# A change to a kernel

A Trainium2 kernel in raw Bass. Each change is traced through the code before it is run; then its result is given, and at the end why.

## The inputs

From the reference program:

~~~python
D_MODEL = 1024
BATCH = 1
SEQ = 1024
DEPTH = 1
CHUNK = 64
Q_BLOCK = 128
SPARSE_Q_BLOCK = 64
D_MIX = D_MODEL
A_HEADS = 4
A_QK_DIM = 64
A_V_DIM = 2 * A_QK_DIM
A_WIDTH = A_HEADS * A_V_DIM
A_QK_WIDTH = A_HEADS * 2 * A_QK_DIM
B_HEADS = 8
B_HEAD_DIM = 64
B_WIDTH = B_HEADS * B_HEAD_DIM
IDX_HEADS = 4
IDX_DIM = 64
TOPK_MAX = 256
N_BUCKETS = 32
MAX_DISTANCE = 128
N_BIAS_HEADS = A_HEADS + B_HEADS
EPS = 1e-6
SPLIT_SIZES = (A_QK_WIDTH, A_QK_WIDTH, A_WIDTH, A_WIDTH,
               B_WIDTH, B_WIDTH, B_WIDTH, B_WIDTH,
               IDX_HEADS * IDX_DIM, IDX_DIM, IDX_HEADS)
D_IN_PROJ = sum(SPLIT_SIZES)
kernel_name = "hybrid_diffattn_dsa_streaming_block"
_drawn_inputs = setup_inputs
def setup_inputs(seed: int = 0) -> dict:
    key = jax.random.key(seed)
    ks = jax.random.split(key, 12)
    f32 = jnp.float32
    x = jax.random.normal(ks[0], (BATCH, SEQ, D_MODEL), f32)
    norm_w = 1.0 + 0.01 * jax.random.normal(ks[1], (DEPTH, D_MODEL), f32)
    w_in = jax.random.normal(ks[2], (DEPTH, D_MODEL, D_IN_PROJ), f32) * D_MODEL ** -0.5
    w_out = jax.random.normal(ks[3], (DEPTH, D_MIX, D_MODEL), f32) * D_MIX ** -0.5
    lambda_q1 = 0.1 * jax.random.normal(ks[4], (DEPTH, A_QK_DIM), f32)
    lambda_k1 = 0.1 * jax.random.normal(ks[5], (DEPTH, A_QK_DIM), f32)
    lambda_q2 = 0.1 * jax.random.normal(ks[6], (DEPTH, A_QK_DIM), f32)
    lambda_k2 = 0.1 * jax.random.normal(ks[7], (DEPTH, A_QK_DIM), f32)
    subln_w = 1.0 + 0.01 * jax.random.normal(ks[8], (DEPTH, A_V_DIM), f32)
    rel_bias = 0.5 * jax.random.normal(ks[9], (N_BUCKETS, N_BIAS_HEADS), f32)
    final_norm_w = 1.0 + 0.01 * jax.random.normal(ks[10], (D_MODEL,), f32)
    return {"x": x, "norm_w": norm_w, "w_in": w_in, "w_out": w_out,
            "lambda_q1": lambda_q1, "lambda_k1": lambda_k1,
            "lambda_q2": lambda_q2, "lambda_k2": lambda_k2,
            "subln_w": subln_w, "rel_bias": rel_bias, "final_norm_w": final_norm_w}
def setup_inputs(seed=0):
    import zlib
    import numpy as np
    out = dict(_drawn_inputs(seed))
    spreads = {}
    factors = {'norm_w': 6.452,
     'lambda_k1': 5.597,
     'lambda_q2': 5.953,
     'subln_w': 8.0,
     'final_norm_w': 5.843}
    for name, (base, spread) in spreads.items():
        noise = np.random.default_rng([zlib.crc32(name.encode()), seed]).standard_normal(out[name].shape)
        drawn = base * np.exp(spread * noise) if base else spread * noise
        out[name] = __import__('jax').numpy.asarray(drawn.astype(out[name].dtype))
    for name, factor in factors.items():
        out[name] = (out[name] * factor).astype(out[name].dtype)
    return out
~~~

## The kernel

This version passes the check below. Parts that the changes do not touch are left out, as marked.

~~~python
import math
import concourse.bass as bass
import numpy as np
from concourse import mybir
SEQ, D_MODEL = 1024, 1024
P = 128
CHUNK = 64
TILES = SEQ // P
DB = D_MODEL // P
WIDTH = 512
HALF = 512
HEAD = 64
BLOCKS = WIDTH // P
A_HEADS, B_HEADS = 4, 8
IDX_HEADS = 4
IDX_COL = 8 * WIDTH
IDX_COLS = IDX_HEADS * HEAD + HEAD + IDX_HEADS
TOPK = 256
SEL0 = TOPK // P
BUCKETS, MAX_DISTANCE = 32, 128
EPS = 1e-6
LAMBDA_INIT = 0.8 - 0.6 * math.exp(0.0)
QK_SCALE = HEAD ** -0.5
IDX_SCALE = IDX_HEADS ** -0.5 * HEAD ** -0.5
MASKED = 1e30
UNSEEN = -3e38
# ... lines 27 to 29 left out
RELS = 3 * P
BAND = 2 * P
SW = 3
# ... lines 33 to 46 left out
def build(nc, x, norm_w, w_in, w_out, lambda_q1, lambda_k1, lambda_q2, lambda_k2, subln_w,
# ... lines 48 to 51 left out
    def place(name, shape, dt, at=None):
        size = int(np.prod(shape[1:])) * (2 if dt == bf16 else 4)
        if at is None:
            at = top[0]
            top[0] += (size + 31) // 32 * 32
        return nc.alloc_sbuf_tensor_at(name, shape, dt, offset=at), at
    big_hi, big_hi_at = place("big_hi", [P, DB, SEQ], f32r)
    big_lo, big_lo_at = place("big_lo", [P, DB, SEQ], f32r)
# ... lines 60 to 66 stand in the diff
    for i in range(SEL0, TILES):
        score_off[i] = total
        total += P * (i + 1)
    score, _ = place("score", [P, max(total, TILES * WIDTH)], f32)
    mixB, _ = place("mixB", [P, TILES, WIDTH], f32, at=score_at)
    mask, mask_at = place("mask", [P, total], bf16)
    bias, bias_at = place("bias", [P, A_HEADS + B_HEADS, BAND], f32)
    w_raw, w_raw_at = place("w_raw", [P, SW, WIDTH], f32)
    probs, probs_at = place("probs", [P, 4, SEQ], f32)
    w_hi, w_hi_at = place("w_hi", [P, SW, WIDTH], f32r)
    w_lo, _ = place("w_lo", [P, SW, WIDTH], f32r)
    ident, _ = place("ident", [P, P], f32)
    identb, _ = place("identb", [P, P], bf16)
    subln, _ = place("subln", [P, P], f32)
    o_tmp, o_tmp_at = place("o_tmp", [P, 4, P], f32)
    sq_junk, _ = place("sq_junk", [P, P], bf16)
    nw, _ = place("nw", [P, DB], f32)
    probs_x, probs_x_at = place("probs_x", [P, 1, SEQ], f32)
    iw, _ = place("iw", [P, TILES * IDX_HEADS], f32)
    small, _ = place("small", [P, 128], f32)
    top8, _ = place("top8", [P, TILES - SEL0, 8], f32)
# ... lines 88 to 90 left out
    qT_r, _ = place("qT_r", [P, BLOCKS, SEQ], f32r, at=qT_at)
    kT_r, _ = place("kT_r", [P, BLOCKS, SEQ], f32r, at=kT_at)
# ... lines 93 to 100 left out
    q_part, _ = place("q_part", [HEAD, HALF], f32r, at=o_tmp_at)
    biasA_hi, _ = place("biasA_hi", [P, A_HEADS, BAND], f32r)
    biasA_lo, _ = place("biasA_lo", [P, A_HEADS, BAND], f32r, at=bias_at)
    ident_r, _ = place("ident_r", [P, P], f32r)
    k1_low = [place(f"k1_zero_low{b}", [P, SEQ], f32r)[0] for b in range(2)]
    assert top[0] <= nc.sbuf_usable_end, (top[0], nc.sbuf_usable_end)
    w_tail, _ = place("w_tail", [P, 2, WIDTH], f32, at=w_hi_at + 2 * ROW)
# ... lines 108 to 113 stand in the diff
    relu, _ = place("relu", [P, 2, SEQ], f32, at=probs_at)
    table, _ = place("table", [BUCKETS, A_HEADS + B_HEADS], f32, at=probs_at)
    nw8, _ = place("nw8", [DB, P], f32, at=probs_at + 8192)
    sel, _ = place("sel", [BUCKETS, RELS], f32, at=probs_at + 64)
    band, _ = place("band", [A_HEADS + B_HEADS, RELS], f32, at=v_at + 12288)
    mx_hi, _ = place("mx_hi", [P, 2, DB, P], f32r, at=qT_at)
    mx_lo, _ = place("mx_lo", [P, 2, DB, P], f32r, at=qT_at + 8192)
    xres, _ = place("xres", [P, 2, D_MODEL], f32, at=kT_at)
    fw, _ = place("fw", [P, D_MODEL], f32, at=kT_at + 8192)
    y, _ = place("y", [P, 2, D_MODEL], f32, at=v_at)
    y_out, _ = place("y_out", [P, 2, D_MODEL], f32, at=v_at + 8192)
    y_junk, _ = place("y_junk", [P, D_MODEL], bf16, at=kT_at + 12288)
    rstd = small[:, 0:8]
    t_a = small[:, 8:10]
    warm = small[:, 126:127]
    ssx = small[:, 10:18]
# ... lines 130 to 139 left out
    varx = small[:, 118:126]
    from contextlib import ExitStack
    ctx = ExitStack()
    with ctx:
        def sem(name):
            return ctx.enter_context(nc.semaphore(name))
        psum = ctx.enter_context(nc.psum_tensor("psum", [P, 8 * HALF], f32))
        scratch = nc.dram_tensor("bias_scratch", [P * (A_HEADS + B_HEADS) * RELS], f32, kind="Internal")
        compact = nc.dram_tensor("bias_row", [(A_HEADS + B_HEADS) * RELS], f32, kind="Internal")
        def bank(n):
            return psum[:, n * HALF:(n + 1) * HALF]
        def pair(n):
            return psum[:, n * 2 * HALF:(n + 1) * 2 * HALF]
        x_loaded = [sem(f"x_loaded{t}") for t in range(TILES)]
        consts_loaded = sem("consts_loaded")
        table_loaded = sem("table_loaded")
        nw_loaded = sem("nw_loaded")
        nw_turned = sem("nw_turned")
        nw_moved = sem("nw_moved")
# ... lines 159 to 162 left out
        w_loaded = [sem(f"w_loaded{r}") for r in range(SW)]
# ... lines 164 to 168 left out
        x_var = sem("x_var")
        x_root = sem("x_root")
        x_rstd = sem("x_rstd")
        x_scaled = [sem("x_scaled_dve"), sem("x_scaled_pool")]
# ... lines 173 to 175 left out
        hT_lo = sem("hT_lo")
        lam_sums = sem("lam_sums")
        lam_exp = sem("lam_exp")
        band_ready = sem("band_ready")
        band_out = sem("band_out")
        w_hi_made = sem("w_hi_made")
        w_lo_made = sem("w_lo_made")
# ... lines 183 to 188 stand in the diff
        idx_ready = sem("idx_ready")
        idx_relu = sem("idx_relu")
        idx_added = sem("idx_added")
# ... lines 192 to 219 left out
        dve_own = sem("dve_own")
        pool_own = sem("pool_own")
        GROUPS = [(IDX_COL, IDX_COLS, "T")]
# ... lines 223 to 231 stand in the diff
        STEPS = BLOCKS * TILES
        def place_of(ph, s):
            return s // TILES, ORDER[ph][s % TILES]
# ... lines 235 to 250 left out
        S_BANKS, O_BANK, T_BANK = 5, 5, 6
        score_bank, bank_free = {}, {}
        last = [-1] * S_BANKS
        for u in range(4 * STEPS):
            need = 1 if place_of(u // (2 * STEPS), u // 2 % STEPS)[1] < HALF // P else 2
            first = min(range(S_BANKS - need + 1), key=lambda k: (max(last[k:k + need]), k))
# ... lines 257 to 262 left out
        for q in range(n):
            mover[q] = q % 2 if q >= quads_A else 0
            moves[q] = sum(mover[k] == mover[q] for k in range(q + 1))
        def wait_moved(q):
# ... lines 267 to 281 stand in the diff
        def units_before(ph, b):
            return 2 * (ph * STEPS + b * TILES)
        LATE = CHUNKS + 12
# ... lines 285 to 291 stand in the diff
                    sp.dma_start(table[:, :], rel_bias).then_inc(table_loaded, 16)
# ... lines 293 to 299 stand in the diff
                    src = w_in[0, d * P:(d + 1) * P, c0:c0 + cols]
                else:
                    d, half = divmod(n - CHUNKS, 2)
# ... lines 303 to 314 stand in the diff
            sp.wait_ge(band_stored, 16)
            sp.dma_start(bass.AP(scratch, 0, [[nh * RELS, P], [1, nh * RELS]]),
                         bass.AP(compact, 0, [[0, P], [1, nh * RELS]])).then_inc(band_stored, 16)
            sp.wait_ge(band_stored, 32)
            def load_bias(h):
                sp.dma_start(bias[:, h, :],
                             bass.AP(scratch, h * RELS + P - 1, [[nh * RELS - 1, P], [1, BAND]])
                             ).then_inc(bias_loaded, 16)
            def copy_keys(ph, b):
                _, k0, k1 = stacks[ph][b % 2]
# ... lines 325 to 330 stand in the diff
                load_chunk(n)
            for b in range(BLOCKS):
                copy_keys(0, b)
            sp.wait_ge(s_ready, units_before(0, BLOCKS - 1))
# ... lines 335 to 342 left out
            wait_chunk_used(sp, CHUNKS - 1)
# ... lines 344 to 353 left out
            sp.wait_ge(pv_done, quads_through(1, STEPS - 1))
            sp.dma_start(fw[:, :], final_norm_w.rearrange("(o n) -> o n", o=1).to_broadcast([P, D_MODEL])
                         ).then_inc(fw_loaded, 16)
            for t in range(TILES + 1):
                if t < TILES:
                    if t >= 2:
                        sp.wait_ge(y_summed, 2 * t - 2)
                    sp.dma_start(xres[:, t % 2, :], x[0, t * P:(t + 1) * P, :]
                                 ).then_inc(xres_loaded[t % 2], 16)
                if t >= 1:
                    for half in range(2):
                        cols = slice(half * HALF, (half + 1) * HALF)
                        sp.wait_ge(y_scaled, 2 * t + half - 1)
                        sp.dma_start(out[0, (t - 1) * P:t * P, cols], y_out[:, (t - 1) % 2, cols]
                                     ).then_inc(stored[(t - 1) % 2], 16)
            sp.wait_ge(stored[0], 16 * TILES)
            sp.wait_ge(stored[1], 16 * TILES)
        @block.gpsimd
        def _(pool):
            own = [0]
            def link(ins):
                own[0] += 1
                ins.then_inc(pool_own, 1)
                pool.wait_ge(pool_own, own[0])
            for tile in (ident, identb):
                link(pool.memset(tile[:, :], 0.0))
                pool.affine_select(out=tile[:, :], in_=tile[:, :], compare_op=ALU.not_equal, fill=1.0,
                                   base=0, pattern=[[-1, P]], channel_multiplier=1
# ... lines 382 to 394 stand in the diff
                                   ).then_inc(w_lo_made, 1)
            def rounded(out, src):
                return pool.tensor_scalar(out, src, 1.0, 0.0, ALU.mult, ALU.add)
            def rest(out, src, high):
                return pool.tensor_tensor(out, src, high.bitcast(f32), ALU.subtract)
# ... lines 400 to 426 left out
            def split_part(ph, b, j):
                if j == 0 and b == 1:
                    wait_chunk_used(pool, (A_GROUPS, B_GROUPS)[ph][-1] * DB + DB - 1)
# ... lines 430 to 432 left out
            def project_low(ph):
                last = (A_GROUPS, B_GROUPS)[ph][-1]
# ... lines 435 to 447 stand in the diff
            link(rounded(biasA_hi[:, :, :], bias[:, 0:A_HEADS, :]))
            rest(biasA_lo[:, :, :], bias[:, 0:A_HEADS, :], biasA_hi[:, :, :]).then_inc(biasA_split, 1)
# ... lines 450 to 452 left out
            for s in range(STEPS):
                b, i = place_of(0, s)
                g = mixA[:, i, b * P:(b + 1) * P]
                if s == 0:
                    pool.wait_ge(bank_moved, moved[B_GROUPS[0]])
                pool.wait_ge(o_moved, s + 1)
                pool.tensor_tensor(g, g, o_tmp[:, s % 4, :], ALU.mult).then_inc(o_gated, 1)
# ... lines 460 to 469 left out
            for n in range(B_GROUPS[0] * DB + 1, B_GROUPS[-1] * DB):
                low(n)
                if n in (B_GROUPS[1] * DB, B_GROUPS[1] * DB + 4, B_GROUPS[2] * DB, B_GROUPS[2] * DB + 4):
# ... lines 473 to 482 left out
                    for s in steps:
                        b, i = place_of(0, s)
                        g = mixA[:, i, b * P:(b + 1) * P]
                        pool.tensor_tensor(g, g, subln[:, :], ALU.mult).then_inc(mixA_done, 1)
            project_low(1)
            def w_out_parts(n):
                d, half = divmod(n - CHUNKS, 2)
                dst = slice(half * WIDTH, (half + 1) * WIDTH)
                pool.wait_ge(w_loaded[n % SW], 16 * (n // SW + 1))
                pool.tensor_scalar(big_hi[:, d, dst], w_staged(n), 1.0, 0.0, ALU.mult, ALU.add
                                   ).then_inc(wout_hi, 1)
                pool.wait_ge(wout_hi, n - CHUNKS + 1)
                pool.tensor_tensor(big_lo[:, d, dst], w_staged(n),
                                   big_hi[:, d, dst].bitcast(f32), ALU.subtract).then_inc(w_lo_made, 1)
            for b in range(1, BLOCKS):
                for j in range(4):
                    split_part(1, b, j)
# ... lines 500 to 506 stand in the diff
        @block.scalar
        def _(act):
            act.wait_ge(warm_made, 1)
            act.activation(warm, warm, ACT.Sqrt)
# ... lines 511 to 558 stand in the diff
                    elif g in (A_GROUPS[2], B_GROUPS[2]):
                        ins = act.activation(v[:, t, :], bank(t), ACT.Copy)
                    else:
                        if g == B_GROUPS[3] and t == 0:
                            act.wait_ge(mask_made, TILES - SEL0)
                        ins = act.activation((mixA if g == A_GROUPS[3] else mixB)[:, t, :], bank(t),
                                             ACT.Silu)
                    ins.then_inc(bank_moved, 1)
            def project(groups, last):
                for g in groups:
                    for d in range(DB):
                        if g * DB + d >= started[0]:
                            high(g * DB + d)
                        if d == 1 and g > groups[0]:
                            move(g - 1)
# ... lines 574 to 594 stand in the diff
            def exp(ph, s, m):
                length = P * (place_of(ph, s)[1] + 1)
# ... lines 597 to 651 left out
            for t in range(TILES + 1):
# ... lines 653 to 661 left out
                if t >= 1:
# ... lines 663 to 670 left out
                    act.activation(rstd[:, t - 1:t], varx[:, t - 1:t], ACT.Sqrt).then_inc(y_root, 1)
        @block.tensor
        def _(pe):
            pe.wait_ge(consts_made, 2)
# ... lines 675 to 710 stand in the diff
                            if t == O_BANK:
# ... lines 712 to 727 stand in the diff
                            hs = slice(t * P, (t + 1) * P)
                            o = bank(t)
                            passes = [(big_hi[:, d, hs], w_hi[:, r, :]), (big_hi[:, d, hs], w_lo[:, r, :]),
                                      (big_lo[:, d, hs], w_hi[:, r, :])]
                        for k, (a, b) in enumerate(passes):
                            ins = pe.matmul(o, a, b, start=(d == 0 and k == 0),
                                            stop=(d == DB - 1 and k == 2))
                        if d == DB - 1:
# ... lines 736 to 769 stand in the diff
                b, i = place_of(ph, s)
                length = P * (i + 1)
                u = (ph * STEPS + s) * 2 + m
                if ph == 1 and bank_free[u] < 2 * STEPS or bank_free[u] < 0:
                    end = score_bank[u] + (1 if length <= HALF else 2)
                    pe.wait_ge(bank_moved, moved[(A_GROUPS, B_GROUPS)[ph][-1]] + end)
# ... lines 776 to 787 left out
                if masked:
                    pe.wait_ge(mask_made, TILES - SEL0)
# ... lines 790 to 870 left out
            for t in range(TILES):
# ... lines 872 to 874 left out
                for half in range(2):
                    if t >= 2:
                        pe.wait_ge(y_summed, 2 * (t - 2) + half + 1)
                    cols = slice(half * HALF, (half + 1) * HALF)
# ... lines 879 to 885 stand in the diff
                    ins.then_inc(y_ready, 1)
        @block.vector
        def _(dve):
            own = [0]
            def link(ins):
                own[0] += 1
                ins.then_inc(dve_own, 1)
                dve.wait_ge(dve_own, own[0])
            def inverse_root(root, var, done, a):
                link(dve.reciprocal(root, root))
                link(dve.tensor_tensor(a, root, root, ALU.mult))
                link(dve.tensor_tensor(a, a, var, ALU.mult))
                link(dve.tensor_scalar(a, a, -0.5, 1.5, ALU.mult, ALU.add))
                ins = dve.tensor_tensor(root, root, a, ALU.mult)
                if done is None:
                    link(ins)
                else:
                    ins.then_inc(done, 1)
            nh = A_HEADS + B_HEADS
            def low_h(n):
# ... lines 906 to 964 stand in the diff
            dve.wait_ge(bias_loaded, 16 * A_HEADS)
            dve.memset(bias[0:CHUNK, 0:A_HEADS, BAND - CHUNK:BAND], MASKED).then_inc(bias_masked, 1)
            def select(rounds, first=SEL0, end=TILES):
                for _ in range(rounds):
                    for i in range(first, end):
                        sc = score[:, score_off[i]:score_off[i] + P * (i + 1)]
# ... lines 971 to 973 left out
                    for i in range(first, end):
                        sc = score[:, score_off[i]:score_off[i] + P * (i + 1)]
# ... lines 976 to 1073 left out
            def finishB(s):
# ... lines 1075 to 1078 left out
                for m in range(2):
                    g = mixB[:, i, b * P + m * HEAD:b * P + (m + 1) * HEAD]
                    ins = dve.scalar_tensor_tensor(out=g, in0=bank(O_BANK)[:, m * HEAD:(m + 1) * HEAD],
# ... lines 1082 to 1152 left out
        args.append(nc.dram_tensor(name, a.shape, f32, kind="ExternalInput").ap())
# ... lines 1154 to 1157 left out
~~~

## The check

Each version is built for the chip and then run in the instruction-level simulator with its race detector on. The run must end, and the outputs must be finite and agree with the reference within bounds. A version can fail by a data race, a semaphore race, a deadlock, NaN or inf, wrong values, a read of memory that it has not written, or a refusal by the build. The simulator fills memory that was never written with NaN and refuses most reads of bytes that still belong to an earlier tile.

## Change 1, to the kernel above

~~~diff
--- before.py
+++ after.py
@@ -60,7 +60,7 @@
     qT, qT_at = place("qT", [P, BLOCKS, SEQ], f32)
     kT, kT_at = place("kT", [P, BLOCKS, SEQ], f32)
     v, v_at = place("v", [P, TILES, WIDTH], f32)
-    mixA, _ = place("mixA", [P, TILES, WIDTH], f32)
+    mixA, mixA_at = place("mixA", [P, TILES, WIDTH], f32)
     score_at = top[0]
     score_off = {}
     total = 0
@@ -108,6 +108,8 @@
     lam4, _ = place("lam4", [P, 4, HEAD], f32, at=mask_at + 4096)
     xs, _ = place("xs", [P, TILES, D_MODEL], f32, at=qT_at)
     x_junk, _ = place("x_junk", [P, D_MODEL], bf16, at=probs_at + 12 * 1024)
+    widx_hi, _ = place("widx_hi", [P, DB, IDX_COLS], f32r, at=mixA_at)
+    widx_lo, _ = place("widx_lo", [P, DB, IDX_COLS], f32r, at=bias_at)
     iqT, _ = place("iqT", [P, 2, SEQ], f32, at=v_at)
     ikT, _ = place("ikT", [P, SEQ], f32, at=v_at + 8192)
     iwT, _ = place("iwT", [IDX_HEADS, SEQ], f32, at=mask_at)
@@ -183,6 +185,10 @@
         chunk_used = sem("chunk_used")
         bank_ready = sem("bank_ready")
         bank_moved = sem("bank_moved")
+        widx_hi_made = sem("widx_hi_made")
+        widx_lo_made = sem("widx_lo_made")
+        idx_moved = sem("idx_moved")
+        iwT_moved = sem("iwT_moved")
         ik_moved = sem("ik_moved")
         iw_ready = sem("iw_ready")
         iw_moved = sem("iw_moved")
@@ -223,9 +229,9 @@
         for g in range(2):
             for n in range(4):
                 GROUPS.append(((4 * g + n) * WIDTH, WIDTH, "T" if n < 2 else "N"))
-        banks = [6] + [8] * 8
-        before = [sum(banks[:g]) for g in range(10)]
-        moved = [0] + [n - 1 for n in before[1:]]
+        IDX_BANKS = ([0, 1, 2], [6, 7, 0])
+        before = [0] + [6 + 8 * g for g in range(9)]
+        moved = [0] + [n - 6 for n in before[1:]]
         A_GROUPS, B_GROUPS = range(1, 5), range(5, 9)
         CHUNKS = len(GROUPS) * DB
         ORDER = ([2, 4, 6, 7, 5, 3, 1, 0], [3, 5, 2, 0, 1, 4, 6, 7])
@@ -267,15 +273,27 @@
             nc.tensor.wait_ge(t_moved[mover[q]], moves[q])
         def quads_through(ph, s):
             return quads[ph, s][-1][0] + 1
-        def column_block(g, t):
-            c, half = divmod(t, 2)
-            return ((2, 0, 1)[c] if g == 0 else c), half
+        EARLY = 2 * IDX_HEADS
+        def idx_scores(n, c0, c1):
+            first = 1 + n % 2 if n < EARLY else 2 * (n % 4)
+            return psum[:, first * HALF + c0:first * HALF + c1]
+        def h_bank(n):
+            return bank(n if n < DB else 3 + n % DB % 3)
+        def idx_cols(half, c):
+            return slice(HALF // 2 if half == 0 and c < 2 else half * HALF, (half + 1) * HALF)
+        def column_block(t):
+            return divmod(t, 2)
         def wait_chunk_used(eng, n):
             g, d = divmod(n, DB)
             if d == DB - 1:
                 eng.wait_ge(bank_ready, before[g + 1])
             else:
-                eng.wait_ge(chunk_used, g * (DB - 1) + d + 1)
+                eng.wait_ge(chunk_used, (g - 1) * (DB - 1) + d + 1)
+        def wait_split(eng, n):
+            if n < DB:
+                eng.wait_ge(widx_lo_made, n + 1)
+            else:
+                eng.wait_ge(w_lo_made, n - DB + 1)
         def w_staged(n):
             r = n % SW
             return w_raw[:, r, :] if n < CHUNKS or r == 0 else w_tail[:, r - 1, :]
@@ -285,7 +303,7 @@
         block = ctx.enter_context(nc.Block())
         @block.sync
         def _(sp):
-            for t in range(TILES):
+            def load_x(t):
                 sp.dma_start(xs[:, t, :], x[0, t * P:(t + 1) * P, :]).then_inc(x_loaded[t], 16)
                 if t == 0:
                     sp.dma_start(nw8[:, :], norm_w.rearrange("o (c p) -> (o c) p", p=P)).then_inc(nw_loaded, 16)
@@ -293,7 +311,7 @@
                     sp.dma_start(sel[:, :], selector).then_inc(table_loaded, 16)
             def load_chunk(n):
                 if n >= SW:
-                    sp.wait_ge(w_lo_made, n - SW + 1)
+                    wait_split(sp, n - SW)
                 if n < CHUNKS:
                     c0, cols, _ = GROUPS[n // DB]
                     d = n % DB
@@ -303,12 +321,19 @@
                     cols = WIDTH
                     src = w_out[0, d * P:(d + 1) * P, half * WIDTH:(half + 1) * WIDTH]
                 sp.dma_start(w_staged(n)[:, 0:cols], src).then_inc(w_loaded[n % SW], 16)
-            for n in range(DB + SW):
+            for t in range(TILES):
+                load_x(t)
+                if t == TILES // 2 - 1:
+                    for n in range(SW):
+                        load_chunk(n)
+            for n in range(SW, DB):
                 load_chunk(n)
-                if n == 0:
+                if n == SW:
                     sp.dma_start(subln[:, :], subln_w.to_broadcast([P, P])).then_inc(consts_loaded, 16)
                     for k, row in enumerate((lambda_q1, lambda_k1, lambda_q2, lambda_k2)):
                         sp.dma_start(lam4[:, k, :], row.to_broadcast([P, HEAD])).then_inc(consts_loaded, 16)
+            for n in range(DB, DB + SW):
+                load_chunk(n)
             nh = A_HEADS + B_HEADS
             sp.wait_ge(band_out, 1)
             sp.dma_start(bass.AP(compact, 0, [[RELS, nh], [1, RELS]]), band[:, :]).then_inc(band_stored, 16)
@@ -325,6 +350,7 @@
                 sp.wait_ge(kh_made, ph * BLOCKS + b + 1)
                 sp.dma_start(k0[HEAD:P, :].bitcast(f32), k0[0:HEAD, :].bitcast(f32)).then_inc(kh_copied[b % 2], 16)
                 sp.dma_start(k1[0:HEAD, :].bitcast(f32), k1[HEAD:P, :].bitcast(f32)).then_inc(kh_copied[b % 2], 16)
+            sp.wait_ge(bank_ready, before[1])
             for h in range(A_HEADS):
                 load_bias(h)
             for n in range(DB + SW, B_GROUPS[0] * DB):
@@ -382,13 +408,12 @@
                                    ).then_inc(consts_made, 1)
             for tile in k1_low:
                 pool.memset(tile[0:HEAD, :].bitcast(f32), 0.0)
-            for t in range(1, TILES, 2):
-                pool.wait_ge(x_rstd, t // 2 + 1)
-                pool.tensor_scalar(xs[:, t, :], xs[:, t, :], rstd[:, t:t + 1], 0.0, ALU.mult, ALU.add
-                                   ).then_inc(x_scaled[1], 1)
+            pool.wait_ge(x_rstd, 1)
+            pool.tensor_scalar(xs[:, 1, :], xs[:, 1, :], rstd[:, 1:2], 0.0, ALU.mult, ALU.add
+                               ).then_inc(x_scaled[1], 1)
             def low(n):
                 cols = GROUPS[n // DB][1]
-                pool.wait_ge(w_hi_made, n + 1)
+                pool.wait_ge(w_hi_made, n - DB + 1)
                 r = n % SW
                 pool.tensor_tensor(w_lo[:, r, 0:cols], w_raw[:, r, 0:cols],
                                    w_hi[:, r, 0:cols].bitcast(f32), ALU.subtract
@@ -435,13 +460,19 @@
                 for d in range(DB):
                     low(last * DB + d)
                     if d in (1, 3, DB - 1):
-                        pool.wait_ge(w_lo_made, last * DB + d + 1)
+                        wait_split(pool, last * DB + d)
                     if d in (1, 3):
                         pool.wait_ge(bank_moved, moved[last - 1])
                         split_k(ph, 0, (d - 1) // 2)
                 split_q(ph, 0, 0)
                 split_q(ph, 0, 1)
-            for n in range(A_GROUPS[-1] * DB):
+            for d in range(DB):
+                raw = w_raw[:, d % SW, 0:IDX_COLS]
+                pool.wait_ge(w_loaded[d % SW], 16 * (d // SW + 1))
+                rounded(widx_hi[:, d, :], raw).then_inc(widx_hi_made, 1)
+                pool.wait_ge(widx_hi_made, d + 1)
+                rest(widx_lo[:, d, :], raw, widx_hi[:, d, :]).then_inc(widx_lo_made, 1)
+            for n in range(DB, A_GROUPS[-1] * DB):
                 low(n)
             pool.wait_ge(bias_masked, 1)
             link(rounded(ident_r[:, :], ident[:, :]))
@@ -500,7 +531,7 @@
                 if b < BLOCKS - 1:
                     for n in range(CHUNKS + 6 * (b - 1), CHUNKS + 6 * b):
                         w_out_parts(n)
-                    pool.wait_ge(w_lo_made, CHUNKS + 6 * b)
+                    wait_split(pool, CHUNKS + 6 * b - 1)
             pool.wait_ge(s_ready, 4 * STEPS)
             for n in range(LATE, CHUNKS + 2 * DB):
                 w_out_parts(n)
@@ -511,48 +542,50 @@
             def high(n):
                 cols = GROUPS[n // DB][1]
                 act.wait_ge(w_loaded[n % SW], 16 * (n // SW + 1))
-                if n >= SW:
+                if n >= DB + SW:
                     wait_chunk_used(act, n - SW)
                 act.activation(w_hi[:, n % SW, 0:cols], w_raw[:, n % SW, 0:cols], ACT.Copy
                                ).then_inc(w_hi_made, 1)
             def high_h(n):
                 half, d = divmod(n, DB)
                 act.wait_ge(hT_ready, n + 1)
-                act.activation(big_hi[:, d, half * HALF:(half + 1) * HALF], bank(d), ACT.Copy,
+                act.activation(big_hi[:, d, half * HALF:(half + 1) * HALF], h_bank(n), ACT.Copy,
                                scale=nw[:, d:d + 1]).then_inc(hT_hi, 1)
-            for t in range(TILES):
+            def square(t):
                 act.wait_ge(x_loaded[t], 16)
                 if t >= 1:
                     act.wait_ge(x_squared, t)
                 act.activation(x_junk[:, :], xs[:, t, :], ACT.Square, accum_out=ssx[:, t:t + 1]
                                ).then_inc(x_squared, 1)
-                if t == TILES - 1:
-                    act.wait_ge(nw_moved, 1)
-                    high_h(0)
-                if t % 2 == 1:
-                    act.wait_ge(x_var, t // 2 + 1)
-                    act.activation(rstd[:, t - 1:t + 1], varx[:, t - 1:t + 1], ACT.Sqrt).then_inc(x_root, 1)
-            for n in range(1, 2 * DB):
+            def root(t):
+                act.wait_ge(x_var, t // 2 + 1)
+                act.activation(rstd[:, t:t + 2], varx[:, t:t + 2], ACT.Sqrt).then_inc(x_root, 1)
+            for t in (0, 2):
+                square(t)
+                square(t + 1)
+                root(t)
+            square(4)
+            act.wait_ge(nw_moved, 1)
+            high_h(0)
+            high_h(1)
+            square(5)
+            high_h(2)
+            root(4)
+            high_h(3)
+            square(6)
+            high_h(4)
+            square(7)
+            high_h(5)
+            root(6)
+            for n in range(6, DB + 2):
                 high_h(n)
-                if n in (DB - 1, DB, DB + 2):
-                    high({DB - 1: 0, DB: 1, DB + 2: 2}[n])
             def move(g):
                 kind = GROUPS[g][2]
-                for t in range(banks[g]):
-                    if g == 0 and t == 1:
-                        continue
+                for t in range(8):
                     act.wait_ge(bank_ready, before[g] + t + 1)
-                    c, half = column_block(g, t)
+                    c, half = column_block(t)
                     cols = slice(half * HALF, (half + 1) * HALF)
-                    if g == 0:
-                        if c < 2:
-                            ins = act.activation(iqT[:, c, cols], bank(t), ACT.Copy)
-                        else:
-                            act.activation(ikT[0:HEAD, cols], bank(t)[0:HEAD, :], ACT.Copy)
-                            act.activation(ikT[HEAD:P, cols], bank(t)[0:HEAD, :], ACT.Copy)
-                            ins = act.activation(iwT[:, cols], bank(t)[HEAD:HEAD + IDX_HEADS, :],
-                                                 ACT.Copy, scale=IDX_SCALE)
-                    elif kind == "T":
+                    if kind == "T":
                         is_q = g in (A_GROUPS[0], B_GROUPS[0])
                         ins = act.activation((qT if is_q else kT)[:, c, cols], bank(t), ACT.Copy,
                                              scale=-QK_SCALE if is_q else 1.0)
@@ -574,21 +607,42 @@
                     started[0] = max(started[0], (g + 1) * DB)
                 if last:
                     move(groups[-1])
-            started = [3]
-            project([0], False)
+            def move_iq(half, c):
+                act.wait_ge(bank_ready, 3 * half + c + 2)
+                cols = idx_cols(half, c)
+                act.activation(iqT[:, c, cols], bank(IDX_BANKS[half][c + 1])[:, 0:cols.stop - cols.start],
+                               ACT.Copy).then_inc(idx_moved, 1)
+            def move_ik(twin):
+                act.wait_ge(bank_ready, 1)
+                act.activation(ikT[twin * HEAD:(twin + 1) * HEAD, 0:HALF],
+                               bank(IDX_BANKS[0][0])[0:HEAD, :], ACT.Copy).then_inc(idx_moved, 1)
+            def relu_of(n):
+                length = P * (SEL0 + n // IDX_HEADS + 1)
+                act.wait_ge(idx_ready, n + 1)
+                if n >= 2:
+                    act.wait_ge(idx_added, n - 1)
+                act.activation(relu[:, n % 2, 0:length], idx_scores(n, 0, length), ACT.Relu
+                               ).then_inc(idx_relu, 1)
+            move_ik(0)
+            move_ik(1)
+            move_iq(0, 0)
+            move_iq(0, 1)
+            for d in range(2, 5):
+                high_h(DB + d)
+            for n in range(3):
+                relu_of(n)
+                high_h(DB + 5 + n)
             high(DB)
+            relu_of(3)
             high(DB + 1)
-            started[0] = DB + 2
-            move(0)
-            n = 0
-            for i in range(SEL0, TILES):
-                for h in range(IDX_HEADS):
-                    act.wait_ge(idx_ready, n + 1)
-                    if n >= 2:
-                        act.wait_ge(idx_added, n - 1)
-                    act.activation(relu[:, n % 2, 0:P * (i + 1)], pair(n % 4)[:, 0:P * (i + 1)],
-                                   ACT.Relu).then_inc(idx_relu, 1)
-                    n += 1
+            relu_of(4)
+            high(DB + 2)
+            relu_of(5)
+            move_iq(1, 0)
+            move_iq(1, 1)
+            for n in range(6, (TILES - SEL0) * IDX_HEADS):
+                relu_of(n)
+            started = [DB + SW]
             act.wait_ge(lam_sums, 2)
             act.activation(lam_e, lam_s, ACT.Exp).then_inc(lam_exp, 1)
             project(list(A_GROUPS), True)
@@ -675,36 +729,84 @@
             pe.wait_ge(nw_loaded, 16)
             pe.transpose(bank(7)[:, 0:DB], nw8[:, :], ident[0:DB, 0:DB]).then_inc(nw_turned, 1)
             def turn_x(tt, d):
-                ins = pe.transpose(bank(d)[:, tt % 4 * P:(tt % 4 + 1) * P],
+                ins = pe.transpose(h_bank(tt // 4 * DB + d)[:, tt % 4 * P:(tt % 4 + 1) * P],
                                    xs[:, tt, d * P:(d + 1) * P], ident[:, :])
                 if tt % 4 == 3:
                     ins.then_inc(hT_ready, 1)
-            for tt in range(4):
-                pe.wait_ge(x_scaled[tt % 2], tt // 2 + 1)
+            for tt in range(TILES // 2):
+                if tt == 1:
+                    pe.wait_ge(x_scaled[1], 1)
+                else:
+                    pe.wait_ge(x_scaled[0], max(tt, 1))
                 for d in range(DB):
                     if tt == 0 and d == DB - 1:
                         pe.wait_ge(nw_moved, 1)
                     turn_x(tt, d)
-            for d in range(DB):
-                pe.wait_ge(hT_lo, d + 1)
-                for tt in range(4, TILES):
-                    if d == 0:
-                        pe.wait_ge(x_scaled[tt % 2], tt // 2 + 1)
+            def turn_late(d):
+                if d == 0:
+                    pe.wait_ge(x_scaled[0], TILES - 1)
+                elif d >= 3:
+                    pe.wait_ge(hT_lo, DB + d - 2)
+                for tt in range(TILES // 2, TILES):
                     turn_x(tt, d)
             def bias_rows():
                 pe.wait_ge(table_loaded, 32)
-                pe.wait_ge(hT_lo, 2 * DB)
-                pe.matmul(bank(6)[0:A_HEADS + B_HEADS, 0:RELS], table[:, :], sel[:, :], start=True, stop=True
+                pe.matmul(bank(2)[0:A_HEADS + B_HEADS, P:P + RELS], table[:, :], sel[:, :], start=True, stop=True
                           ).then_inc(band_ready, 1)
+            def turn_iw(tiles, at):
+                for t in tiles:
+                    ins = pe.transpose(at[:, 4 * t:4 * t + 4], iwT[:, t * P:(t + 1) * P],
+                                       ident[0:IDX_HEADS, 0:IDX_HEADS])
+                ins.then_inc(iw_ready, 1)
+            def project_idx(half, d):
+                pe.wait_ge(widx_lo_made, d + 1)
+                pe.wait_ge(hT_lo, half * DB + d + 1)
+                for t, c in enumerate((2, 0, 1)):
+                    if d == 0 and half == 0:
+                        pe.wait_ge(hT_lo, t + 1)
+                    elif d == 0 and t == 2:
+                        pe.wait_ge(idx_moved, 2)
+                        pe.wait_ge(iwT_moved, 1)
+                    hs = idx_cols(half, c)
+                    ws = slice(c * P, min(IDX_COLS, (c + 1) * P))
+                    o = bank(IDX_BANKS[half][t])[0:ws.stop - ws.start, 0:hs.stop - hs.start]
+                    for k, (a, b) in enumerate(((widx_hi, big_hi), (widx_hi, big_lo), (widx_lo, big_hi))):
+                        ins = pe.matmul(o, a[:, d, ws], b[:, d, hs], start=(d == 0 and k == 0),
+                                        stop=(d == DB - 1 and k == 2))
+                    if d == DB - 1:
+                        ins.then_inc(bank_ready, 1)
+            def score_idx(n):
+                i, h = SEL0 + n // IDX_HEADS, n % IDX_HEADS
+                if n == 0:
+                    pe.wait_ge(idx_moved, 4)
+                elif n == 1:
+                    pe.wait_ge(iw_moved, 1)
+                    pe.wait_ge(band_out, 1)
+                elif n < EARLY:
+                    pe.wait_ge(idx_relu, n - 1)
+                elif n == EARLY:
+                    pe.wait_ge(idx_relu, EARLY - 1)
+                    pe.wait_ge(idx_moved, 6)
+                    pe.wait_ge(ik_moved, 2)
+                elif n == EARLY + 1:
+                    pe.wait_ge(idx_relu, EARLY)
+                elif n == EARLY + 2:
+                    pe.wait_ge(iw_moved, 2)
+                elif n >= EARLY + 4:
+                    pe.wait_ge(idx_relu, n - 3)
+                rows = slice(HEAD * (h % 2), HEAD * (h % 2) + HEAD)
+                for c in range(0, P * (i + 1), HALF):
+                    w = min(HALF, P * (i + 1) - c)
+                    ins = pe.matmul(idx_scores(n, c, c + w), iqT[rows, h // 2, i * P:(i + 1) * P],
+                                    ikT[rows, c:c + w], start=True, stop=True)
+                ins.then_inc(idx_ready, 1)
             def project(g):
                 c0, cols, kind = GROUPS[g]
                 for d in range(DB):
                     n = g * DB + d
                     r = n % SW
-                    pe.wait_ge(w_lo_made, n + 1)
-                    if g == 0:
-                        pe.wait_ge(hT_lo, DB + d + 1)
-                    for t in range(banks[g]):
+                    wait_split(pe, n)
+                    for t in range(8):
                         if d == 0 and g == A_GROUPS[0]:
                             pe.wait_ge(idx_relu, (TILES - SEL0) * IDX_HEADS - 3 + t // 2)
                         elif d == 0 and g == B_GROUPS[0]:
@@ -712,16 +814,13 @@
                                 pe.wait_ge(o_moved, STEPS)
                             elif t >= T_BANK:
                                 wait_moved(quads_A - 1)
-                        elif d == 0 and g > 0:
+                        elif d == 0:
                             pe.wait_ge(bank_moved, moved[g - 1] + t + 1)
-                        if g == 0 and d == 0:
-                            pe.wait_ge(hT_lo, DB + t + 1)
                         if kind == "T":
-                            c, half = column_block(g, t)
-                            m = min(P, cols - c * P)
-                            ws = slice(c * P, c * P + m)
+                            c, half = column_block(t)
+                            ws = slice(c * P, (c + 1) * P)
                             hs = slice(half * HALF, (half + 1) * HALF)
-                            o = bank(t)[0:m, :]
+                            o = bank(t)
                             passes = [(w_hi[:, r, ws], big_hi[:, d, hs]), (w_hi[:, r, ws], big_lo[:, d, hs]),
                                       (w_lo[:, r, ws], big_hi[:, d, hs])]
                         else:
@@ -736,34 +835,32 @@
                             ins.then_inc(bank_ready, 1)
                     if d < DB - 1:
                         ins.then_inc(chunk_used, 1)
-                    if g == 0 and d == 1:
-                        bias_rows()
-            project(0)
-            n = 0
-            for i in range(SEL0, TILES):
-                for h in range(IDX_HEADS):
-                    if n == 0:
-                        pe.wait_ge(bank_moved, 3)
-                        pe.wait_ge(ik_moved, 1)
-                    elif n == 2:
-                        pe.wait_ge(bank_moved, moved[1])
-                    elif n == 3:
-                        pe.wait_ge(band_out, 1)
-                        for t in range(TILES):
-                            ins = pe.transpose(bank(7)[:, 4 * t:4 * t + 4], iwT[:, t * P:(t + 1) * P],
-                                               ident[0:IDX_HEADS, 0:IDX_HEADS])
-                        ins.then_inc(iw_ready, 1)
-                    elif n >= 4:
-                        pe.wait_ge(idx_relu, n - 3)
-                    if n == 7:
-                        pe.wait_ge(iw_moved, 1)
-                    rows = slice(HEAD * (h % 2), HEAD * (h % 2) + HEAD)
-                    for c in range(0, P * (i + 1), HALF):
-                        w = min(HALF, P * (i + 1) - c)
-                        ins = pe.matmul(pair(n % 4)[:, c:c + w], iqT[rows, h // 2, i * P:(i + 1) * P],
-                                        ikT[rows, c:c + w], start=True, stop=True)
-                    ins.then_inc(idx_ready, 1)
-                    n += 1
+            for d in range(DB - 1):
+                project_idx(0, d)
+            turn_late(0)
+            turn_late(1)
+            project_idx(0, DB - 1)
+            turn_late(2)
+            project_idx(1, 0)
+            turn_late(3)
+            pe.wait_ge(idx_moved, 4)
+            bias_rows()
+            turn_iw(range(SEL0, TILES // 2), bank(2))
+            project_idx(1, 1)
+            turn_late(4)
+            for n in range(3):
+                score_idx(n)
+                project_idx(1, n + 2)
+                turn_late(n + 5)
+            for n in range(3, 6):
+                score_idx(n)
+                project_idx(1, n + 2)
+            score_idx(6)
+            score_idx(7)
+            pe.wait_ge(iwT_moved, 2)
+            turn_iw(range(TILES // 2, TILES), bank(5))
+            for n in range(EARLY, (TILES - SEL0) * IDX_HEADS):
+                score_idx(n)
             for g in A_GROUPS:
                 project(g)
             def scores(ph, s, m):
@@ -879,7 +976,7 @@
                     o = bank(4 + 2 * (t % 2) + half)
                     for e in range(DB):
                         if t == 0:
-                            pe.wait_ge(w_lo_made, CHUNKS + 2 * e + half + 1)
+                            wait_split(pe, CHUNKS + 2 * e + half)
                         for k, (a, w) in enumerate(((mx_hi, big_hi), (mx_hi, big_lo), (mx_lo, big_hi))):
                             ins = pe.matmul(o, a[:, t % 2, e, :], w[:, e, cols],
                                             start=(e == 0 and k == 0), stop=(e == DB - 1 and k == 2))
@@ -906,59 +1003,100 @@
                 half, d = divmod(n, DB)
                 cols = slice(half * HALF, (half + 1) * HALF)
                 dve.wait_ge(hT_hi, n + 1)
-                dve.scalar_tensor_tensor(out=big_lo[:, d, cols], in0=bank(d), scalar=nw[:, d:d + 1],
+                dve.scalar_tensor_tensor(out=big_lo[:, d, cols], in0=h_bank(n), scalar=nw[:, d:d + 1],
                                          in1=big_hi[:, d, cols].bitcast(f32), op0=ALU.mult,
                                          op1=ALU.subtract).then_inc(hT_lo, 1)
             dve.memset(warm, 1.0).then_inc(warm_made, 1)
             dve.wait_ge(nw_turned, 1)
             dve.tensor_copy(nw[:, :], bank(7)[:, 0:DB]).then_inc(nw_moved, 1)
-            for t in range(0, TILES, 2):
-                two = slice(t, t + 2)
+            def variance(t):
                 dve.wait_ge(x_squared, t + 2)
-                dve.tensor_scalar(varx[:, two], ssx[:, two], 1.0 / D_MODEL, EPS, ALU.mult, ALU.add
+                dve.tensor_scalar(varx[:, t:t + 2], ssx[:, t:t + 2], 1.0 / D_MODEL, EPS, ALU.mult, ALU.add
                                   ).then_inc(x_var, 1)
-                if t == TILES - 2:
-                    low_h(0)
+            def norm(t):
                 dve.wait_ge(x_root, t // 2 + 1)
-                inverse_root(rstd[:, two], varx[:, two], x_rstd, t_a)
+                inverse_root(rstd[:, t:t + 2], varx[:, t:t + 2], x_rstd, t_a)
                 dve.wait_ge(x_rstd, t // 2 + 1)
+            def scale_x(t):
                 dve.tensor_scalar(xs[:, t, :], xs[:, t, :], rstd[:, t:t + 1], None, ALU.mult
                                   ).then_inc(x_scaled[0], 1)
-            for n in range(1, 2 * DB):
+            variance(0)
+            norm(0)
+            scale_x(0)
+            variance(2)
+            norm(2)
+            scale_x(2)
+            scale_x(3)
+            low_h(0)
+            low_h(1)
+            variance(4)
+            low_h(2)
+            norm(4)
+            low_h(3)
+            scale_x(4)
+            low_h(4)
+            scale_x(5)
+            low_h(5)
+            variance(6)
+            norm(6)
+            scale_x(6)
+            low_h(6)
+            scale_x(7)
+            for n in range(7, DB + 2):
                 low_h(n)
+            def move_iwT(half):
+                cols = idx_cols(half, 0)
+                o = bank(IDX_BANKS[half][0])[HEAD:HEAD + IDX_HEADS, HALF - (cols.stop - cols.start):HALF]
+                dve.wait_ge(bank_ready, 3 * half + 1)
+                dve.tensor_scalar(iwT[:, cols], o, IDX_SCALE, None, ALU.mult).then_inc(iwT_moved, 1)
+            def move_iw(tiles, at, count):
+                cols = slice(IDX_HEADS * tiles.start, IDX_HEADS * tiles.stop)
+                dve.wait_ge(iw_ready, count)
+                dve.tensor_copy(iw[:, cols], at[:, cols]).then_inc(iw_moved, 1)
+                dve.wait_ge(iw_moved, count)
+            def add_idx(n):
+                i, h = SEL0 + n // IDX_HEADS, n % IDX_HEADS
+                sc = score[:, score_off[i]:score_off[i] + P * (i + 1)]
+                dve.wait_ge(idx_relu, n + 1)
+                r = relu[:, n % 2, 0:P * (i + 1)]
+                wcol = iw[:, i * IDX_HEADS + h:i * IDX_HEADS + h + 1]
+                if h == 0:
+                    ins = dve.tensor_scalar(sc, r, wcol, None, ALU.mult)
+                else:
+                    dve.wait_ge(idx_added, n)
+                    ins = dve.scalar_tensor_tensor(out=sc, in0=r, scalar=wcol, in1=sc, op0=ALU.mult,
+                                                   op1=ALU.add)
+                ins.then_inc(idx_added, 1)
+                if h == IDX_HEADS - 1:
+                    dve.wait_ge(idx_added, n + 1)
+                    link(dve.memset(score[0:CHUNK, score_off[i] + P * (i + 1) - CHUNK:
+                                          score_off[i] + P * (i + 1)], UNSEEN))
+            move_iwT(0)
+            low_h(DB + 2)
+            low_h(DB + 3)
+            move_iw(range(SEL0, TILES // 2), bank(2), 1)
+            dve.wait_ge(band_ready, 1)
+            dve.tensor_copy(band[:, :], bank(2)[0:nh, P:P + RELS]).then_inc(band_out, 1)
+            low_h(DB + 4)
+            for n in range(3):
+                add_idx(n)
+                low_h(DB + 5 + n)
+            for n in range(3, 6):
+                add_idx(n)
+            move_iwT(1)
+            for twin in range(2):
+                dve.tensor_copy(ikT[twin * HEAD:(twin + 1) * HEAD, HALF:SEQ],
+                                bank(IDX_BANKS[1][0])[0:HEAD, :]).then_inc(ik_moved, 1)
+            for n in range(6, EARLY):
+                add_idx(n)
+            move_iw(range(TILES // 2, TILES), bank(5), 2)
+            for n in range(EARLY, (TILES - SEL0) * IDX_HEADS):
+                add_idx(n)
             dve.wait_ge(consts_loaded, 16 * 5)
             for m in range(2):
                 link(dve.tensor_tensor(lam4[:, 2 * m, :], lam4[:, 2 * m, :], lam4[:, 2 * m + 1, :], ALU.mult))
             for m in range(2):
                 dve.reduce_sum(lam_s[:, m:m + 1], lam4[:, 2 * m, :], AX.X).then_inc(lam_sums, 1)
-            dve.wait_ge(band_ready, 1)
-            dve.tensor_copy(band[:, :], bank(6)[0:nh, 0:RELS]).then_inc(band_out, 1)
-            dve.wait_ge(bank_ready, 2)
-            dve.tensor_copy(ikT[0:HEAD, HALF:SEQ], bank(1)[0:HEAD, :])
-            dve.tensor_copy(ikT[HEAD:P, HALF:SEQ], bank(1)[0:HEAD, :])
-            dve.tensor_scalar(iwT[:, HALF:SEQ], bank(1)[HEAD:HEAD + IDX_HEADS, :], IDX_SCALE, None, ALU.mult
-                              ).then_inc(ik_moved, 1)
-            dve.wait_ge(iw_ready, 1)
-            dve.tensor_copy(iw[:, :], bank(7)[:, 0:TILES * IDX_HEADS]).then_inc(iw_moved, 1)
-            dve.wait_ge(iw_moved, 1)
-            n = 0
-            for i in range(SEL0, TILES):
-                sc = score[:, score_off[i]:score_off[i] + P * (i + 1)]
-                for h in range(IDX_HEADS):
-                    dve.wait_ge(idx_relu, n + 1)
-                    r = relu[:, n % 2, 0:P * (i + 1)]
-                    wcol = iw[:, i * IDX_HEADS + h:i * IDX_HEADS + h + 1]
-                    if h == 0:
-                        ins = dve.tensor_scalar(sc, r, wcol, None, ALU.mult)
-                    else:
-                        dve.wait_ge(idx_added, n)
-                        ins = dve.scalar_tensor_tensor(out=sc, in0=r, scalar=wcol, in1=sc, op0=ALU.mult,
-                                                       op1=ALU.add)
-                    ins.then_inc(idx_added, 1)
-                    n += 1
-                dve.wait_ge(idx_added, n)
-                link(dve.memset(score[0:CHUNK, score_off[i] + P * (i + 1) - CHUNK:
-                                      score_off[i] + P * (i + 1)], UNSEEN))
             dve.wait_ge(lam_exp, 1)
             link(dve.tensor_tensor(neglam, lam_e[:, 1:2], lam_e[:, 0:1], ALU.subtract))
             link(dve.tensor_scalar(neglam, neglam, -LAMBDA_INIT, None, ALU.add))
~~~

### Trace

1. Hunks in order.
   - Placement: `mixA_at` is kept. `widx_hi` goes at `mixA_at` and `widx_lo` at `bias_at`.
   - Semaphores: `widx_hi_made`, `widx_lo_made`, `idx_moved` and `iwT_moved` are added.
   - Tables: `IDX_BANKS`, `before` and `moved` change. Helpers `idx_scores`, `h_bank`, `idx_cols` and `wait_split` are new, and `wait_chunk_used` now counts from group 1.
   - sync: chunks 0..2 load between x tiles 3 and 4, and `load_bias` waits for `bank_ready`.
   - gpsimd: only x tile 1 is scaled there, and index weights are split into `widx_*`.
   - scalar: squares, `high_h`, index moves and relus are interleaved.
   - tensor: `project_idx`, `turn_late`, `bias_rows` (bank 2), `turn_iw` (banks 2 and 5) and `score_idx` are interleaved.
   - vector: x scaling, `low_h`, `move_iwT`, `move_iw` and `add_idx` are interleaved.

2. Space. `widx_hi` and `widx_lo` take 8·324·4 = 10368 bytes each, inside `mixA` (16384) and `bias` (12·256·4 = 12288). No `top[0]` growth occurs.
   - Could `load_bias` overwrite `widx_lo` while it is in use? sync has `sp.wait_ge(bank_ready, before[1])` = 6, the last index matmul, and PE finishes matmuls in program order.
   - `mixA` is first written by the Silu move of group 4, which needs a later `bank_ready`.

3. Counts. `before` = [0, 6, 14, ..., 70] and `moved` = [0, 0, 8, 16, ...].
   - Group 2 bank t waits `bank_moved` t+1, which fits because index moves no longer increment `bank_moved`.
   - `w_lo_made` now starts at chunk 8, and `wait_split(n)` gives n-7.
   - Chunk 11 waits `w_lo_made` 1. `low(8)` waits `w_hi_made` 1. `high(11)` waits chunk 8 used: (1-1)·7+0+1 = 1. Chunk 15 uses `bank_ready` 14. All agree with the increments.
   - The old `CHUNKS + 6 * b` becomes n-7 with n = CHUNKS+6b-1, eight lower, as expected.

4. Index weights. For d = 0..7, `rounded` and then `rest` read slot d%3 under `w_loaded` 16·(d//3+1).
   - Chunk 3 reloads slot 0 after `widx_lo_made` 1, and chunk 10 reloads slot 1 after 8. Both reads precede these.
   - `rest` reads `widx_hi` after `pool.wait_ge(widx_hi_made, d + 1)`, so PE's wait on `widx_lo_made` covers both tensors.

5. Normalization. vector scales tiles 0, 2, 3, 4, 5, 6, 7 and gpsimd scales tile 1.
   - PE waits `x_scaled[0]` at 1, 2, 3 for tiles 0, 2, 3, and 7 for the late half. That order matches.
   - `x_squared` 2, 4, 6, 8 gates variances. `x_root` 1..4 gates `norm`, and each `norm` ends by waiting on `x_rstd`.
   - Scalar's `high_h(2)` before `root(4)` needs only `hT_ready` 3, which comes from tiles 0..3. vector reaches `variance(4)` after `low_h(1)`, needing `high_h(1)` and `square(5)`, both earlier on scalar. No circle forms.

6. Transposed-x banks. Late d uses banks 3, 4, 5, 3, 4, 5, 3, 4.
   - `turn_late(0)` follows `project_idx(0, 6)`, which waited `hT_lo` 7, so banks 3..5 are drained.
   - `turn_late(3)` waits 9 (`low_h(8)` on bank 3), `turn_late(5)` 11 (`low_h(10)` on bank 5), and `turn_late(7)` 13 (`low_h(12)` on bank 4). Each names the correct reader.

7. Index projection banks. Half 0 uses 0, 1, 2, gated by `hT_lo` t+1. Half 1 uses 6, 7, 0.
   - Banks 6 and 7 are free because `project_idx(1, 0)` waits `hT_lo` 9.
   - Bank 0 is free after `idx_moved` 2 and `iwT_moved` 1.
   - Open accumulation groups in 6, 7, 0 are interleaved only with writes to banks 1..5, so no `start` clears their bits.
   - Query columns 256:512 in half 0 cover tiles 2 and 3, and `score_idx` begins at tile 2.

8. Bank 0 reads overlap: scalar's `move_ik` and vector's `move_iwT(0)` both need only `bank_ready` 1. Is that a bank conflict?
   - Scalar reads partitions 0:64 (quadrants 0, 1) and vector reads 64:68 (quadrant 2).
   - The Trainium skill's PSUM page says collisions are per bank × 32-partition quadrant, and that pairs on different quadrants of one bank ran clean. The pair is legal, though it is the tightest new access. In half 1 vector alone reads bank 6.

9. Bank 2. `pe.wait_ge(idx_moved, 4)` drains it before `bias_rows` writes columns 128:512 and `turn_iw` writes columns 8:16.
   - `iwT` half 0 was awaited in `project_idx(1, 0)`.
   - Score 1, the next writer, waits `iw_moved` 1 and `band_out` 1, covering both vector readers.
   - `relu` overlays `table` and `sel`. `relu_of(0)` waits `idx_ready` 1, after the PE matmul that reads them.

10. Scores. n < 8 uses banks 1 and 2 with widths 384 and 512. n = 2 waits `idx_relu` 1, n = 7 waits 6.
   - n = 8 uses banks 0, 1: `idx_relu` 7, `idx_moved` 6, `ik_moved` 2.
   - n = 9 uses banks 2, 3: `idx_relu` 8, with `hT_lo` 16 already awaited.
   - n = 10 uses banks 4, 5: `iw_moved` 2 clears bank 5.
   - n = 11 uses banks 6, 7: `iwT_moved` 2, `ik_moved` 2 and `idx_moved` 6 were already awaited.
   - n = 12 waits `idx_relu` 9, and n = 23 waits 20. Group 1 waits 21..24 by bank pair.
   - An odd h starts at row 64, but banks 1 and 2 each keep one parity in the early phase; later reuse waits for a relu.

11. Late halves of `iqT` and `ikT` are written at columns 512:1024 while early scores read 256:512 and 0:512: disjoint. `iw` columns 8:16 and 16:32 precede `add_idx` 0 and 8, each followed by a wait on `iw_moved`. `move_iw` leaves columns 0:8 unwritten, and the printed reader starts at 8.

12. Deadlock around the mixed region.
   - PE score 2 needs relu 0, which scalar runs after `high_h(12)`. That needs `turn_late(4)`, which precedes score 0.
   - vector's `low_h(11)` before `move_iw` needs `high_h(11)`, from `turn_late(3)`, before PE's `idx_moved` 4 wait. Scalar does the four moves before `high_h(10)`.
   - relu 2 needs add 0. `high_h(15)` needs `turn_late(7)`, after `project_idx(1, 4)` with `hT_lo` 13.
   - `high(8)`..`high(10)` need only chunks gated by `widx_lo_made` 6..8.
   - Scalar's `move_iq(1, 1)` needs `bank_ready` 6, after score 5 with `idx_relu` 4. relu 5 is issued before it. `turn_iw` for the late tiles needs `iwT_moved` 2, after add 5. Every chain ends.

13. sync waits `band_out` after loading chunk 10. PE reaches `bias_rows` without chunk 11, and the `bank_ready` 6 wait then needs only index work. `band` at `v_at + 12288` is stored before chunk 11 loads, so before `v` is written. Unprinted lines are not judged.

14. Weighing: no fault followed. The riskiest new access is the simultaneous read of bank 0 by scalar and vector, closed by `[HEAD:HEAD + IDX_HEADS` lying in another quadrant than `[0:HEAD, :]`. The forecast is a pass, with residual risk in unprinted counts and a coarser bank check.

Verdict before the run: it passes the check (chance of passing: 83 in 100).

### Result

The version passed the check. It also gave the right result on a Trainium2 chip.

## Why change 1 passed

A near version failed with a data race:

~~~text
PsumBankConflict: PSUM bank conflict (core 0): DVE READ(psum) and the earlier PE WRITE(psum) both use PSUM bank 2, partitions 0-31, and nothing orders them: the earlier instruction is PE instruction #133 and engine DVE is only synchronized with PE instructions through #132.
Prior Instruction I-2638 :  PE Matmult wait:S[table_loaded]>=32 out=[dt.float32@psum_set+1152:[[4096, 12], [1, 384]]] in=[dt.float32@sel_107_set:[[384, 32], [1, 384]], dt.float32@table_105_set:[[12, 32], [1, 12]]] start_tensor_calc=True stop_tensor_calc=True tile_size=(32, 32) tile_position=(0, 0)  update:S[band_ready]++1
[cut]
~~~

From that version to this one:

~~~diff
--- before.py
+++ after.py
@@ -613,8 +613,8 @@
                 act.activation(iqT[:, c, cols], bank(IDX_BANKS[half][c + 1])[:, 0:cols.stop - cols.start],
                                ACT.Copy).then_inc(idx_moved, 1)
-            def move_ik(half, twin):
-                act.wait_ge(bank_ready, 3 * half + 1)
-                act.activation(ikT[twin * HEAD:(twin + 1) * HEAD, idx_cols(half, 2)],
-                               bank(IDX_BANKS[half][0])[0:HEAD, :], ACT.Copy).then_inc(idx_moved, 1)
+            def move_ik(twin):
+                act.wait_ge(bank_ready, 1)
+                act.activation(ikT[twin * HEAD:(twin + 1) * HEAD, 0:HALF],
+                               bank(IDX_BANKS[0][0])[0:HEAD, :], ACT.Copy).then_inc(idx_moved, 1)
             def relu_of(n):
                 length = P * (SEL0 + n // IDX_HEADS + 1)
@@ -624,6 +624,6 @@
                 act.activation(relu[:, n % 2, 0:length], idx_scores(n, 0, length), ACT.Relu
                                ).then_inc(idx_relu, 1)
-            move_ik(0, 0)
-            move_ik(0, 1)
+            move_ik(0)
+            move_ik(1)
             move_iq(0, 0)
             move_iq(0, 1)
@@ -639,5 +639,4 @@
             high(DB + 2)
             relu_of(5)
-            move_ik(1, 0)
             move_iq(1, 0)
             move_iq(1, 1)
@@ -788,6 +787,6 @@
                 elif n == EARLY:
                     pe.wait_ge(idx_relu, EARLY - 1)
-                    pe.wait_ge(idx_moved, 7)
-                    pe.wait_ge(ik_moved, 1)
+                    pe.wait_ge(idx_moved, 6)
+                    pe.wait_ge(ik_moved, 2)
                 elif n == EARLY + 1:
                     pe.wait_ge(idx_relu, EARLY)
@@ -846,6 +845,6 @@
             turn_late(3)
             pe.wait_ge(idx_moved, 4)
+            bias_rows()
             turn_iw(range(SEL0, TILES // 2), bank(2))
-            bias_rows()
             project_idx(1, 1)
             turn_late(4)
@@ -1086,6 +1085,7 @@
                 add_idx(n)
             move_iwT(1)
-            dve.wait_ge(bank_ready, 4)
-            dve.tensor_copy(ikT[HEAD:P, HALF:SEQ], bank(IDX_BANKS[1][0])[0:HEAD, :]).then_inc(ik_moved, 1)
+            for twin in range(2):
+                dve.tensor_copy(ikT[twin * HEAD:(twin + 1) * HEAD, HALF:SEQ],
+                                bank(IDX_BANKS[1][0])[0:HEAD, :]).then_inc(ik_moved, 1)
             for n in range(6, EARLY):
                 add_idx(n)
~~~

The place most easily broken is bank 2, which holds both the index-weight transposes (`turn_iw`, columns 8 to 15) and the bias matmul (`psum_set+1152`, 384 columns). DVE's `move_iw` reads it after only `dve.wait_ge(iw_ready, count)`. That wait must therefore cover every earlier PE write there.

In this version `bias_rows()` comes before `turn_iw(range(SEL0, TILES // 2), bank(2))`. PE matmuls complete in program order, as the skill's tensor page states, so `iw_ready` 1, on the second transpose, implies that the bias matmul is done.

In the near version `turn_iw` came first. The message names the bias matmul (it waits `table_loaded` and updates `band_ready`) as PE #133, while DVE was synchronized through #132. The DVE read is not printed, but the code leaves only `move_iw`'s copy: by count PE #132 is the second transpose, which raises `iw_ready`, and the band copy waits `band_ready`, which covers #133. Its columns differ from the matmul's, but the rule is by bank and 32-partition quadrant; the message gives partitions 0-31.

The next writer, score 1, waits `iw_moved` 1 and `band_out` 1. The other changed lines, moving the second-half `ikT` copy that was still on ACT to DVE, do not touch bank 2.

The trace in hindsight. Step 9 reached bank 2 and gave the waits on both sides, but it never said that `iw_ready` must cover the bias matmul during `move_iw`, so the deciding order went unstated. Step 10 is right that "banks 1 and 2 each keep one parity in the early phase", since `1 + n % 2` keeps one parity of h per bank, but its "later reuse waits for a relu" is too broad: it overlooks n = 10 and n = 11, which wait on `iw_moved` 2 or on nothing new; the banks are free through step 10's own other lines. The pass settles in the simulator step 8's doubt about scalar and vector sharing bank 0 in different quadrants; the chip run gave right values. Step 13 leaves unprinted lines unjudged.

To carry over. When two PE results share a PSUM bank and quadrant and PE does not wait for the first reader between the two writes, check that the semaphore the first reader waits on is raised after the last of those writes, even where their columns differ.
